# A change to a kernel

A Trainium2 kernel in Tile for eight cores. Each change is traced through the code before it is run; then its result is given, and at the end why.

## The inputs

From the reference program:

~~~python
D_MODEL = 1024
BATCH = 1
SEQ = 1024
DEPTH = 1
RET_HEADS = 4
RET_HEAD_DIM = 128
RET_WIDTH = RET_HEADS * RET_HEAD_DIM
RET_CHUNK = 128
SWA_Q_HEADS = 8
SWA_KV_HEADS = 2
SWA_HEAD_DIM = 64
SWA_WIDTH = SWA_Q_HEADS * SWA_HEAD_DIM
SWA_KV_WIDTH = SWA_KV_HEADS * SWA_HEAD_DIM
WINDOW = 128
MIX_WIDTH = RET_WIDTH + SWA_WIDTH
IN_COLS = 4 * RET_WIDTH + SWA_WIDTH + 2 * SWA_KV_WIDTH
ROPE_THETA = 10000.0
PEER_HEADS = 8
PEER_N_KEYS = 128
PEER_N_EXPERTS = PEER_N_KEYS * PEER_N_KEYS
PEER_QUERY_DIM = 256
PEER_HALF = PEER_QUERY_DIM // 2
PEER_TOPK = 16
PEER_TOKEN_BLOCK = 128
LN_EPS = 1e-5
GN_EPS = 1e-6
ALPHA = (2.0 * DEPTH) ** 0.25
BETA = (8.0 * DEPTH) ** -0.25
NEG_INF = -1e30
kernel_name = "hymba_retnet_swa_peer_deepnorm"
_drawn_inputs = setup_float32
def setup_float32(seed: int = 0) -> dict:
    key = jax.random.key(0)
    ks = jax.random.split(key, 13)
    f32 = jnp.float32
    col_scale = jnp.concatenate([
        jnp.ones((2 * RET_WIDTH,), f32),
        jnp.full((RET_WIDTH,), BETA, f32),
        jnp.ones((RET_WIDTH,), f32),
        jnp.ones((SWA_WIDTH + SWA_KV_WIDTH,), f32),
        jnp.full((SWA_KV_WIDTH,), BETA, f32),
    ])
    x = jax.random.normal(ks[0], (BATCH, SEQ, D_MODEL), f32)
    w_in = jax.random.normal(ks[1], (DEPTH, D_MODEL, IN_COLS), f32) * (D_MODEL ** -0.5) * col_scale
    ret_gn_w = 1.0 + 0.02 * jax.random.normal(ks[2], (DEPTH, RET_WIDTH), f32)
    swa_sinks = 0.5 * jax.random.normal(ks[3], (DEPTH, SWA_Q_HEADS), f32)
    w_out = jax.random.normal(ks[4], (DEPTH, MIX_WIDTH, D_MODEL), f32) * (MIX_WIDTH ** -0.5) * BETA
    ln1_w = 1.0 + 0.02 * jax.random.normal(ks[5], (DEPTH, D_MODEL), f32)
    ln1_b = 0.02 * jax.random.normal(ks[6], (DEPTH, D_MODEL), f32)
    w_pq = jax.random.normal(ks[7], (DEPTH, D_MODEL, PEER_HEADS * PEER_QUERY_DIM), f32) * (D_MODEL ** -0.5)
    peer_sub_keys = jax.random.normal(ks[8], (DEPTH, PEER_HEADS, 2, PEER_N_KEYS, PEER_HALF), f32) * (PEER_HALF ** -0.5)
    peer_u = jax.random.normal(ks[9], (DEPTH, PEER_N_EXPERTS, D_MODEL), f32) * (D_MODEL ** -0.5) * BETA
    peer_v = jax.random.normal(ks[10], (DEPTH, PEER_N_EXPERTS, D_MODEL), f32) * BETA
    ln2_w = 1.0 + 0.02 * jax.random.normal(ks[11], (DEPTH, D_MODEL), f32)
    ln2_b = 0.02 * jax.random.normal(ks[12], (DEPTH, D_MODEL), f32)
    return {"x": x, "w_in": w_in, "ret_gn_w": ret_gn_w, "swa_sinks": swa_sinks, "w_out": w_out,
            "ln1_w": ln1_w, "ln1_b": ln1_b, "w_pq": w_pq, "peer_sub_keys": peer_sub_keys,
            "peer_u": peer_u, "peer_v": peer_v, "ln2_w": ln2_w, "ln2_b": ln2_b}
def setup_float32(seed=0):
    import zlib
    import numpy as np
    out = dict(_drawn_inputs(seed))
    spreads = {}
    factors = {'ret_gn_w': 5.7, 'swa_sinks': 8.0, 'ln2_w': 2.829, 'ln2_b': 2.887}
    for name, (base, spread) in spreads.items():
        noise = np.random.default_rng([zlib.crc32(name.encode()), seed]).standard_normal(out[name].shape)
        drawn = base * np.exp(spread * noise) if base else spread * noise
        out[name] = __import__('jax').numpy.asarray(drawn.astype(out[name].dtype))
    for name, factor in factors.items():
        out[name] = (out[name] * factor).astype(out[name].dtype)
    return out
def setup_inputs():
    return {k: jnp.asarray(v).astype(jnp.bfloat16) for k, v in setup_float32(0).items()}
~~~

## The kernel

This version passes the check below.

~~~python
import numpy as np
import ml_dtypes
import concourse.bass as bass
import concourse.tile as tile
from concourse import mybir
from concourse.kernels.custom_comms.mesh import (
    tile_mesh_allgather_device,
    tile_mesh_alltoall_device,
    tile_mesh_reducescatter_device,
)
F32 = mybir.dt.float32
BF = mybir.dt.bfloat16
U32 = mybir.dt.uint32
ALU = mybir.AluOpType
ACT = mybir.ActivationFunctionType
AX = mybir.AxisListType
GROUPS = [list(range(8))]
P = 128
ALPHA = 2.0 ** 0.25
LN_EPS = 1e-5
GN_EPS = 1e-6
CORES = ("core_a", "core_b", "hbm")
PAIR_ROWS = [16 // (a + 1) for a in range(16)]
PAIR_START = [sum(PAIR_ROWS[:a]) for a in range(16)]
NPAIR = sum(PAIR_ROWS)
NS = 32
ND = P - NS
def input_shard_spec():
    return {
        "peer_v": (None, CORES, None),
    }
def _tables():
    log_g = np.log(1.0 - 2.0 ** (-5.0 - np.arange(4, dtype=np.float64)))
    t = np.arange(P, dtype=np.float64)
    def rope(pos, d):
        inv = 1.0 / (10000.0 ** (np.arange(0, d, 2, dtype=np.float64) / d))
        ang = pos[:, None] * inv[None, :]
        c, s = np.cos(ang), np.sin(ang)
        return np.concatenate([c, c], 1), np.concatenate([-s, s], 1)
    tabs, masks = [], []
    for c in range(8):
        pos = c * P + t
        cr, sr = rope(pos, 128)
        cs, ss = rope(pos, 64)
        cp, sp = rope(pos - P, 64)
        sc = 64 ** -0.5
        vs = np.exp(-(t[:, None] + 1) * log_g[None, :]) * 128 ** -0.5
        send = np.broadcast_to(np.exp(-c * P * log_g)[None, :], (P, 4))
        recv = np.broadcast_to(np.exp(c * P * log_g)[None, :], (P, 4))
        mj = np.broadcast_to((np.arange(8) < c).astype(np.float64)[None, :], (P, 8))
        eps = GN_EPS * np.exp(-2 * (t[:, None] + 1) * log_g[None, :])
        tabs.append(np.concatenate([cr, sr, cs, ss, cs * sc, ss * sc, cp, sp, vs, send, recv, mj, eps], 1))
        rel = (t[:, None] + P) - np.arange(2 * P)[None, :]
        ok = (rel >= 0) & (rel < P)
        if c == 0:
            ok = ok & (np.arange(2 * P)[None, :] >= P)
        masks.append(np.where(ok, 0.0, -1e30))
    f32 = np.stack(tabs).astype(np.float32)
    mask = np.stack(masks).astype(ml_dtypes.bfloat16)
    iota = np.broadcast_to(np.arange(P)[None, :], (P, P))
    start = np.repeat(np.broadcast_to(np.array(PAIR_START)[None, :], (P, 16)), 2, axis=1)
    dstart = np.repeat(np.broadcast_to(np.diff(np.array(PAIR_START), prepend=0)[None, :], (P, 16)), 2, axis=1)
    iota2 = np.repeat(iota, 2, axis=1)
    sel = np.zeros((P, P))
    sel[np.arange(P) % 8, np.arange(P)] = 1.0
    cst = np.concatenate([np.eye(P), np.triu(np.ones((P, P))), iota2, start, dstart, sel], 1).astype(ml_dtypes.bfloat16)
    avg = (np.arange(P)[:, None] // 8 == np.arange(P)[None, :] // 8) / 8.0
    return f32, mask, cst, avg.astype(np.float32)
def bc(ap, axis, n):
    shape = list(ap.shape)
    shape.insert(axis, n)
    return ap.unsqueeze(axis).to_broadcast(shape)
def kernel(tc, ins, outs):
    nc = tc.nc
    x, w_in, w_out, w_pq = ins["x"][0], ins["w_in"][0], ins["w_out"][0], ins["w_pq"][0]
    keys, pu, pv = ins["peer_sub_keys"][0], ins["peer_u"][0], ins["peer_v"][0]
    out = outs[0][0]
    f32_np, mask_np, cst_np, avg_np = _tables()
    NT = f32_np.shape[2]
    t_f32 = nc.inline_tensor(f32_np, "t_f32")
    t_mask = nc.inline_tensor(mask_np, "t_mask")
    t_cst = nc.inline_tensor(cst_np, "t_cst")
    t_avg = nc.inline_tensor(avg_np, "t_avg")
    V, S, G, T = nc.vector, nc.scalar, nc.gpsimd, nc.tensor
    import contextlib
    with contextlib.ExitStack() as es:
        cp = es.enter_context(tc.sbuf_pool(name="cp", bufs=1))
        big = es.enter_context(tc.sbuf_pool(name="big", bufs=1))
        es1 = es.enter_context(contextlib.ExitStack())
        wk = es1.enter_context(tc.sbuf_pool(name="p1", bufs=1))
        p1 = wk
        ps = es.enter_context(tc.psum_pool(name="ps", bufs=1))
        def psum(tag, shape, dt=F32, bufs=2):
            return ps.tile(shape, dt, name=tag, tag=tag, bufs=bufs)
        pid = nc.sync.partition_id()
        prev = nc.sync.snap(nc.s_max(pid - 1, 0)) if hasattr(nc, "s_max") else None
        early = big.tile([P, 8192], BF, name="early", tag="hA")
        wgrp = {}
        for nm, lo, hi in (("rk", 512, 1024), ("rv", 1024, 1536), ("sq", 2048, 2560), ("rq", 0, 512), ("rg", 1536, 2048),
                           ("skv", 2560, 2816)):
            wgrp[nm] = (p1.tile([P, 8, hi - lo], BF, name="w_" + nm, tag="w_" + nm), lo, hi)
        wv = w_in.rearrange("(k p) c -> p k c", p=P)
        def load_win(nm):
            t, lo, hi = wgrp[nm]
            for k in range(0, 8, 4 if nm == "skv" else 2):
                kk = k + (4 if nm == "skv" else 2)
                nc.sync.dma_start(out=t[:, k:kk, :], in_=wv[:, k:kk, lo:hi])
        xo = p1.tile([P, 1024], BF, name="xo")
        nc.sync.dma_start(out=xo[:], in_=x[bass.ds(pid * P, P), :])
        cst = cp.tile([P, cst_np.shape[1]], BF, name="cst")
        nc.sync.dma_start(out=cst[:], in_=t_cst[:, :])
        ident, triu, iota2 = cst[:, 0:128], cst[:, 128:256], cst[:, 256:512].rearrange("p (i u) -> p i u", u=2)
        startT, dstartT, sel = cst[:, 512:544], cst[:, 544:576], cst[0:8, 576:704]
        iota16 = cst[:, 256:288]
        load_win("rk")
        tab = p1.tile([P, NT], F32, name="tab")
        nc.sync.dma_start(out=tab[:], in_=t_f32[bass.ds(pid, 1), :, :].rearrange("o p n -> p (o n)"))
        o = 0
        def tk(n):
            nonlocal o
            o += n
            return tab[:, o - n:o]
        cr, sr, cs, ss, csq, ssq, cpv, spv = tk(128), tk(128), tk(64), tk(64), tk(64), tk(64), tk(64), tk(64)
        vs, send, recv, mj, epsr = tk(4), tk(4), tk(4), tk(8), tk(4)
        load_win("rv")
        xp = p1.tile([P, 1024], BF, name="xp", tag="xp")
        nc.sync.dma_start(out=xp[:], in_=x[bass.ds(((pid + 7) % 8) * P, P), :])
        load_win("skv")
        maskb = p1.tile([P, 256], BF, name="maskb")
        nc.sync.dma_start(out=maskb[:], in_=t_mask[bass.ds(pid, 1), :, :].rearrange("o p n -> p (o n)"))
        sink = cp.tile([P, 8], BF, name="sink")
        nc.sync.dma_start(out=sink[:], in_=ins["swa_sinks"][0:1, :].to_broadcast([P, 8]))
        load_win("sq")
        load_win("rq")
        gnw = p1.tile([P, 512], BF, name="gnw")
        nc.sync.dma_start(out=gnw[:], in_=ins["ret_gn_w"][0:1, :].to_broadcast([P, 512]))
        load_win("rg")
        wout = p1.tile([P, 8, 1024], BF, name="wout")
        wov = w_out.rearrange("(k p) c -> p k c", p=P)
        for k in (4, 5, 6, 7, 0, 1, 2, 3):
            nc.sync.dma_start(out=wout[:, k, :], in_=wov[:, k, :])
        lnc = cp.tile([8, 4, 128], BF, name="lnc")
        for i, nm in enumerate(("ln1_w", "ln1_b", "ln2_w", "ln2_b")):
            nc.sync.dma_start(out=lnc[:, i, :], in_=ins[nm][0].rearrange("(k p) -> k p", p=P))
        UT = big.tile([P, 16, 8, 128], BF, name="UT", tag="UT")
        ust = []
        for i, nm in enumerate(("rk", "rv", "sq", "rq")):
            ust.append(p1.tile([P, 4, 1024], BF, name=f"ust{i}", tag="w_" + nm))
            for j in range(4):
                nc.sync.dma_start(out=ust[i][:, j, :], in_=pu[bass.ds(pid * 2048 + (4 * i + j) * P, P), :])
        keyn = p1.tile([P, 16, 128], BF, name="keyn", tag="w_skv")
        nc.sync.dma_start(out=keyn[:], in_=keys.rearrange("h q k d -> (h q k) d").rearrange("(p r) d -> p r d", p=P))
        avg = cp.tile([P, P], F32, name="avg")
        nc.sync.dma_start(out=avg[:], in_=t_avg[:, :])
        wpq = big.tile([P, 8, 2048], BF, name="wpq", tag="R3")
        wpv = w_pq.rearrange("(k p) c -> p k c", p=P)
        wpd = []
        for i in range(4):
            for k in range(0, 8, 2):
                wpd.append(nc.sync.dma_start(out=wpq[:, k:k + 2, 512 * i:512 * (i + 1)],
                                             in_=wpv[:, k:k + 2, 512 * i:512 * (i + 1)]))
        halfn = cp.tile([P, 16], F32, name="halfn")
        G.memset(halfn[:], -0.5)
        es_m = es1.enter_context(contextlib.ExitStack())
        ET = mybir.EngineType
        es_m.enter_context(tc.manual_schedule(engines={ET.PE, ET.DVE, ET.Activation}))
        def transpose8(dst, src_ap, eng, n=8):
            tp = psum("tp", [P, n, 128], BF)
            for k in range(n):
                T.transpose(tp[:, k, :], src_ap[:, k * 128:(k + 1) * 128], ident)
            if eng is S:
                S.copy(dst, tp[:])
            else:
                V.tensor_copy(dst, tp[:])
        def ut(i, eng):
            transpose8(UT[:, i, :, :], ust[i // 4][:, i % 4, :], eng)
        xT = p1.tile([P, 8, 128], BF, name="xT")
        transpose8(xT[:], xo[:], V)
        mI = p1.tile([P, 7, 128], BF, name="mI")
        for j in range(7):
            V.tensor_scalar(mI[:, j, :], ident, mj[:, j:j + 1], None, op0=ALU.mult)
        def proj(nm, src):
            t, lo, hi = wgrp[nm]
            pj = psum("pj", [P, 512], F32, bufs=3)
            for k in range(8):
                T.matmul(pj[:, 0:hi - lo], src[:, k, :], t[:, k, :], start=(k == 0), stop=(k == 7))
            return pj
        def rope(dst, src, H, D, ct, st, add=None):
            s4 = src.rearrange("p (h d) -> p h d", h=H)
            hd = D // 2
            t1 = wk.tile([P, H, D], F32, name="rp1", tag="rp1", bufs=2)
            t2 = wk.tile([P, H, D], F32, name="rp2", tag="rp2", bufs=2)
            V.tensor_tensor(t1[:], s4, bc(ct, 1, H), op=ALU.mult)
            V.tensor_tensor(t2[:, :, 0:hd], s4[:, :, hd:D], bc(st[:, 0:hd], 1, H), op=ALU.mult)
            V.tensor_tensor(t2[:, :, hd:D], s4[:, :, 0:hd], bc(st[:, hd:D], 1, H), op=ALU.mult)
            (add or G).tensor_tensor(dst.rearrange("p (h d) -> p h d", h=H), t1[:], t2[:], op=ALU.add)
        rk = p1.tile([P, 512], BF, name="rk")
        pj = proj("rk", xT)
        rope(rk[:], pj[:], 4, 128, cr, sr)
        vn = p1.tile([P, 4, 128], BF, name="vn")
        pj = proj("rv", xT)
        V.tensor_tensor(vn[:], pj[:].rearrange("p (h d) -> p h d", h=4), bc(vs, 2, 128), op=ALU.mult)
        kvp = psum("mm", [P, 512], bufs=3)
        for h in range(4):
            T.matmul(kvp[:, h * 128:(h + 1) * 128], rk[:, h * 128:(h + 1) * 128], vn[:, h, :], start=True, stop=True)
        kvm = p1.tile([P, 512], BF, name="kvm")
        V.tensor_tensor(kvm[:].rearrange("p (h d) -> p h d", h=4), kvp[:].rearrange("p (h d) -> p h d", h=4),
                        bc(send, 2, 128), op=ALU.mult)
        kva = early[:, 0:4096].rearrange("p (a b) -> p a b", a=8)
        tile_mesh_allgather_device(tc, kva, kvm[:], "R p f -> S p R f", replica_groups=GROUPS)
        qkT = p1.tile([P, 8, 128], BF, name="qkT")
        tp = psum("tp", [P, 8, 128], BF)
        for h in range(4):
            T.transpose(tp[:, h, :], rk[:, h * 128:(h + 1) * 128], ident)
        S.copy(qkT[:, 4:8, :], tp[:, 0:4, :])
        xpT = p1.tile([P, 8, 128], BF, name="xpT")
        transpose8(xpT[:], xp[:], S)
        sk = p1.tile([P, 2, 128], BF, name="sk")
        sv = p1.tile([P, 2, 128], BF, name="sv")
        for i, (src, ct, st) in enumerate(((xpT, cpv, spv), (xT, cs, ss))):
            pj = proj("skv", src)
            rope(sk[:, i, :], pj[:, 0:128], 2, 64, ct, st)
            S.copy(sv[:, i, :], pj[:, 128:256])
        sq = p1.tile([P, 512], BF, name="sq")
        pj = proj("sq", xT)
        rope(sq[:], pj[:], 8, 64, csq, ssq, V)
        skT = p1.tile([64, 2, 256], BF, name="skT")
        tp = psum("tp", [64, 8, 128], BF)
        for kvh in range(2):
            for i in range(2):
                T.transpose(tp[:, 2 * kvh + i, :], sk[:, i, kvh * 64:(kvh + 1) * 64], ident)
        S.copy(skT[:].rearrange("p k (i t) -> p (k i) t", i=2), tp[:, 0:4, :])
        mx = cp.tile([P, 8], F32, name="mx")
        nmx = cp.tile([P, 8], F32, name="nmx")
        sm = cp.tile([P, 8], F32, name="sm")
        pT = early[:, 6144:8192].rearrange("p (a b c) -> p a b c", a=8, b=2)
        pbs = {}
        def scores(hh):
            sp = psum("mm", [P, 2, 256], bufs=3)
            for j in range(2):
                h = 2 * hh + j
                T.matmul(sp[:, j, :], sqT[:, h, :], skT[:, h // 4, :], start=True, stop=False)
                T.matmul(sp[:, j, :], ident, maskb[:], start=False, stop=True)
            c = slice(2 * hh, 2 * hh + 2)
            V.tensor_reduce(mx[:, c], sp[:], axis=AX.X, op=ALU.max)
            V.tensor_tensor(mx[:, c], mx[:, c], sink[:, c], op=ALU.max)
            V.tensor_scalar(nmx[:, c], mx[:, c], -1.0, None, op0=ALU.mult)
            pb = wk.tile([P, 2, 256], BF, name="pb", tag="pb", bufs=4)
            for j in range(2):
                h = 2 * hh + j
                S.activation(pb[:, j, :], sp[:, j, :], ACT.Exp, bias=nmx[:, h:h + 1], accum_out=sm[:, h:h + 1])
            pbs[hh] = pb
        def ptrans(hh):
            tp = psum("tp", [P, 8, 128], BF)
            for j in range(2):
                for i in range(2):
                    T.transpose(tp[:, 2 * j + i, :], pbs[hh][:, j, i * 128:(i + 1) * 128], ident)
            V.tensor_copy(pT[:, 2 * hh:2 * hh + 2, :, :].rearrange("p a b t -> p (a b) t"), tp[:, 0:4, :])
        rq = p1.tile([P, 512], BF, name="rq")
        pj = proj("rq", xT)
        sqT = p1.tile([64, 8, 128], BF, name="sqT")
        tp = psum("tp", [64, 8, 128], BF)
        for h in range(8):
            T.transpose(tp[:, h, :], sq[:, h * 64:(h + 1) * 64], ident)
        V.tensor_copy(sqT[:], tp[:])
        rope(rq[:], pj[:], 4, 128, cr, sr, V)
        for hh in range(3):
            scores(hh)
        stp = psum("pj", [P, 512], bufs=3)
        for j in range(7):
            T.matmul(stp[:], mI[:, j, :], kva[:, j, :], start=(j == 0), stop=(j == 6))
        pjg = proj("rg", xT)
        tp = psum("tp", [P, 8, 128], BF)
        for h in range(4):
            T.transpose(tp[:, h, :], rq[:, h * 128:(h + 1) * 128], ident)
        V.tensor_copy(qkT[:, 0:4, :], tp[:, 0:4, :])
        st = p1.tile([P, 4, 128], BF, name="st")
        V.tensor_tensor(st[:], stp[:].rearrange("p (h d) -> p h d", h=4), bc(recv, 2, 128), op=ALU.mult)
        scores(3)
        scp = psum("mm", [P, 4, 128], bufs=3)
        for h in range(4):
            T.matmul(scp[:, h, :], qkT[:, 4 + h, :], qkT[:, h, :], start=True, stop=True)
        scT = p1.tile([P, 4, 128], BF, name="scT")
        V.tensor_tensor(scT[:], scp[:], bc(triu, 1, 4), op=ALU.mult)
        sg = p1.tile([P, 512], F32, name="sg")
        th = wk.tile([P, 512], F32, name="th", tag="rp1", bufs=2)
        ptrans(0)
        ptrans(1)
        es8 = cp.tile([P, 8], F32, name="es8")
        V.tensor_tensor(es8[:], sink[:], mx[:], op=ALU.subtract)
        S.activation(es8[:], es8[:], ACT.Exp)
        yp = psum("mm", [P, 4, 128], bufs=3)
        for h in range(4):
            T.matmul(yp[:, h, :], scT[:, h, :], vn[:, h, :], start=True, stop=False)
            T.matmul(yp[:, h, :], qkT[:, h, :], st[:, h, :], start=False, stop=True)
        S.activation(th[:], pjg[:], ACT.Tanh, scale=0.5)
        gs = cp.tile([P, 4, 6], F32, name="gs")
        ga = cp.tile([P, 4, 2], F32, name="ga")
        grs = cp.tile([P, 4], F32, name="grs")
        for h in range(4):
            V.bn_stats(gs[:, h, :], yp[:, h, :])
        V.tensor_scalar(th[:], th[:], 1.0, 0.5, op0=ALU.add, op1=ALU.mult)
        for h in range(4):
            V.bn_aggr(ga[:, h, :], gs[:, h, :])
        V.tensor_tensor(grs[:], ga[:, :, 1], epsr, op=ALU.add)
        G.tensor_tensor(grs[:], grs[:], halfn[:, 0:4], op=ALU.pow)
        V.tensor_tensor(sg[:], th[:], pjg[:], op=ALU.mult)
        G.tensor_tensor(sg[:], sg[:], gnw[:], op=ALU.mult)
        ptrans(2)
        ptrans(3)
        V.tensor_tensor(sm[:], sm[:], es8[:], op=ALU.add)
        V.reciprocal(sm[:], sm[:])
        for i in range(2):
            ut(i, S)
        ymix = p1.tile([P, 1024], BF, name="ymix", tag="xp")
        yo = psum("mm", [P, 512], bufs=3)
        for h in range(8):
            for i in range(2):
                T.matmul(yo[:, h * 64:(h + 1) * 64], pT[:, h, i, :], sv[:, i, (h // 4) * 64:(h // 4 + 1) * 64],
                         start=(i == 0), stop=(i == 1))
        yr = wk.tile([P, 4, 128], F32, name="yr", tag="rp2", bufs=2)
        V.tensor_tensor(ymix[:, 512:1024].rearrange("p (h d) -> p h d", h=8), yo[:].rearrange("p (h d) -> p h d", h=8),
                        bc(sm[:], 2, 64), op=ALU.mult)
        for h in range(4):
            V.tensor_scalar(yr[:, h, :], yp[:, h, :], ga[:, h, 0:1], grs[:, h:h + 1], op0=ALU.subtract, op1=ALU.mult)
        V.tensor_tensor(ymix[:, 0:512], yr[:].rearrange("p h d -> p (h d)"), sg[:], op=ALU.mult)
        yT = p1.tile([P, 8, 128], BF, name="yT", tag="xpT")
        r1 = cp.tile([P, 1024], F32, name="r1")
        ls = cp.tile([P, 2, 6], F32, name="ls")
        la = cp.tile([P, 2], F32, name="la")
        lr = cp.tile([P, 1], F32, name="lr")
        lnT = cp.tile([P, 2, 8], F32, name="lnT")
        po = [psum("pj", [P, 512], F32, bufs=3) for n in range(2)]
        ut(2, S)
        for half in (1, 0):
            tp = psum("tp", [P, 4, 128], BF)
            for k in range(4):
                kk = 4 * half + k
                T.transpose(tp[:, k, :], ymix[:, kk * 128:(kk + 1) * 128], ident)
            if half:
                S.copy(yT[:, 4:8, :], tp[:])
                ut(3, S)
            else:
                V.tensor_copy(yT[:, 0:4, :], tp[:])
        for n in range(2):
            for k in (4, 5, 6, 7, 0, 1, 2, 3):
                T.matmul(po[n][:], yT[:, k, :], wout[:, k, n * 512:(n + 1) * 512], start=(k == 4), stop=(k == 3))
        for n in range(2):
            rst = V.scalar_tensor_tensor(r1[:, n * 512:(n + 1) * 512], xo[:, n * 512:(n + 1) * 512], ALPHA, po[n][:],
                                   op0=ALU.mult, op1=ALU.add)
            V.bn_stats(ls[:, n, :], r1[:, n * 512:(n + 1) * 512])
            if n == 0:
                rst0 = rst
        tp = psum("tp", [P, 8, 128], BF)
        for i in range(2):
            T.transpose(tp[:, 0, i * 8:(i + 1) * 8], lnc[:, i, :], ident[0:8, 0:8])
        S.copy(lnT[:].rearrange("p a b -> p (a b)"), tp[:, 0, 0:16])
        for i in range(4, 7):
            ut(i, S)
        V.bn_aggr(la[:], ls[:].rearrange("p a b -> p (a b)"))
        V.tensor_scalar(lr[:], la[:, 1:2], LN_EPS, None, op0=ALU.add)
        G.tensor_tensor(lr[:], lr[:], halfn[:, 0:1], op=ALU.pow)
        xn = p1.tile([P, 1024], BF, name="xn", tag="sg")
        for n in range(2):
            V.tensor_scalar(xn[:, n * 512:(n + 1) * 512], r1[:, n * 512:(n + 1) * 512], la[:, 0:1], lr[:],
                            op0=ALU.subtract, op1=ALU.mult)
        hT = cp.tile([P, 8, 128], BF, name="hT")
        tph = [psum("tp", [P, 4, 128], BF) for i in range(2)]
        for k in range(8):
            T.transpose(tph[k // 4][:, k % 4, :], xn[:, k * 128:(k + 1) * 128], ident)
        for k in range(4):
            lasth = V.tensor_scalar(hT[:, k, :], tph[0][:, k, :], lnT[:, 0, k:k + 1], lnT[:, 1, k:k + 1],
                                    op0=ALU.mult, op1=ALU.add)
            S.activation(hT[:, k + 4, :], tph[1][:, k, :], ACT.Identity, scale=lnT[:, 0, k + 4:k + 5],
                         bias=lnT[:, 1, k + 4:k + 5])
        hA = big.tile([P, 8, 1024], BF, name="hA", tag="hA")
        tile_mesh_allgather_device(tc, hA[:], hT[:].rearrange("p k t -> p (k t)"), "R p f -> S p R f", replica_groups=GROUPS)
        hA4 = hA[:].rearrange("p r (k t) -> p r k t", k=8)
        mk = cp.tile([P, 2], BF, name="mk")
        mark = G.tensor_copy(mk[0:1, 0:1], hA[0:1, 7, 1023:1024])
        for i, d in enumerate(wpd):
            if i >= 4:
                tc.add_manual_dep(d.ins, (rst0 if i < 9 else lasth if i < 11 else mark).ins.name,
                                  mybir.DependencyInfo(mybir.DependencyClass.Sync, mybir.DependencyReason.DATA),
                                  reason="leave the queues to the exchange")
        nb1 = cp.tile([P, 1], F32, name="nb1")
        V.scalar_tensor_tensor(nb1[:], la[:, 0:1], -1.0, lr[:], op0=ALU.mult, op1=ALU.mult)
        keyT = cp.tile([P, 16, 128], BF, name="keyT")
        for i in range(2):
            transpose8(keyT[:].rearrange("p q (k r) -> p r (q k)", r=16)[:, 8 * i:8 * i + 8, :],
                       keyn[:, 8 * i:8 * i + 8, :].rearrange("p a b -> p (a b)"), S if i else V)
        for i in range(7, 16):
            ut(i, S if i % 2 else V)
        es_m.close()
        es1.close()
        p2 = es.enter_context(tc.sbuf_pool(name="p2", bufs=1, reuse_waits="tile"))
        wk = p2
        qT = p2.tile([P, 16, 128], BF, name="qT", tag="ob")
        hB = p2.tile([P, 1024], BF, name="hB")
        h4 = p2.tile([P, 8, 4, NS], BF, name="h4", tag="oa")
        V.tensor_copy(h4[:], bc(hT[:, :, ND:P], 2, 4))
        transpose8(hB[:].rearrange("p (k d) -> p k d", k=8), h4[:].rearrange("p k g t -> p (k g t)"), S)
        for b in range(4):
            pj = psum("pj", [P, 4, 128], F32, bufs=3)
            for j in range(4):
                hp = 4 * b + j
                for k in range(8):
                    T.matmul(pj[:, j, :], wpq[:, k, hp * 128:(hp + 1) * 128], hT[:, k, :], start=(k == 0), stop=(k == 7))
            qcopy = S.copy(qT[:, 4 * b:4 * b + 4, :], pj[:])
        sc = p2.tile([P, 16, 128], F32, name="sc", tag="sc")
        for b in range(4):
            pj = psum("mm", [P, 4, 128], F32, bufs=3)
            for j in range(4):
                hp = 4 * b + j
                T.matmul(pj[:, j, :], qT[:, hp, :], keyT[:, hp, :], start=True, stop=True)
            S.copy(sc[:, 4 * b:4 * b + 4, :], pj[:])
        lnp = psum("mm", [P, 4, 128], bufs=3)
        T.matmul(lnp[:], sel, lnc[:], start=True, stop=True)
        lnR = cp.tile([P, 4, 128], F32, name="lnR")
        S.copy(lnR[:], lnp[:])
        rn = S.activation(r1[:], r1[:], ACT.Identity, scale=lr[:], bias=nb1[:])
        tc.add_manual_dep(rn.ins if hasattr(rn, "ins") else rn, (qcopy.ins if hasattr(qcopy, "ins") else qcopy).name,
                          mybir.DependencyInfo(mybir.DependencyClass.NoSync, mybir.DependencyReason.DATA), reason="after the exchange")
        hdram = nc.dram_tensor("hdram", [1024 * P], F32)
        nc.sync.dma_start(out=hdram[:].rearrange("(p f) -> p f", p=P), in_=r1[:])
        hres = cp.tile([P, 8, 128], F32, name="hres")
        nc.sync.dma_start(out=hres[:], in_=hdram[:].rearrange("(j q f) -> q j f", q=P, f=128))
        G.tensor_tensor(hres[:], hres[:], bc(lnR[:, 0, :], 1, 8), op=ALU.mult)
        G.tensor_tensor(hres[:], hres[:], bc(lnR[:, 1, :], 1, 8), op=ALU.add)
        G.tensor_scalar(hres[:], hres[:], ALPHA, 0.0, op0=ALU.mult, op1=ALU.add)
        Vw = big.tile([P, 16, 1024], BF, name="Vw", tag="R3")
        for i in range(4):
            nc.sync.dma_start(out=Vw[:, 4 * i:4 * i + 4, :], in_=pv.rearrange("(i p) d -> p i d", p=P)[:, 4 * i:4 * i + 4, :])
        top = p2.tile([P, 16, 16], F32, name="top")
        idx = p2.tile([P, 16, 16], U32, name="idx")
        for hp in range(16):
            w2 = wk.tile([P, 128], F32, name="w2", tag="w2", bufs=2)
            V.max(top[:, hp, 0:8], sc[:, hp, :])
            V.max_index(idx[:, hp, 0:8], top[:, hp, 0:8], sc[:, hp, :])
            V.match_replace(w2[:], top[:, hp, 0:8], sc[:, hp, :], -3.0e38)
            V.max(top[:, hp, 8:16], w2[:])
            V.max_index(idx[:, hp, 8:16], top[:, hp, 8:16], w2[:])
        top4 = top[:].rearrange("p (h q) k -> p h q k", q=2)
        s1, s2 = top4[:, :, 0, :], top4[:, :, 1, :]
        cand = p2.tile([P, 8, NPAIR], F32, name="cand")
        for a in range(5):
            n, s0 = PAIR_ROWS[a], PAIR_START[a]
            V.tensor_tensor(cand[:, :, s0:s0 + n], s2[:, :, 0:n], s1[:, :, a:a + 1].to_broadcast([P, 8, n]), op=ALU.add)
        V.tensor_tensor(cand[:, :, 36:42].rearrange("p h (a b) -> p h a b", a=3), bc(s1[:, :, 5:8], 3, 2),
                        bc(s2[:, :, 0:2], 2, 3), op=ALU.add)
        V.tensor_tensor(cand[:, :, 42:50], s1[:, :, 8:16], s2[:, :, 0:1].to_broadcast([P, 8, 8]), op=ALU.add)
        tv = p2.tile([P, 8, 16], F32, name="tv")
        posi = p2.tile([P, 8, 16], U32, name="posi")
        for h in range(8):
            w3 = wk.tile([P, NPAIR], F32, name="w3", tag="w3", bufs=2)
            V.max(tv[:, h, 0:8], cand[:, h, :])
            V.max_index(posi[:, h, 0:8], tv[:, h, 0:8], cand[:, h, :])
            V.match_replace(w3[:], tv[:, h, 0:8], cand[:, h, :], -3.0e38)
            V.max(tv[:, h, 8:16], w3[:])
            V.max_index(posi[:, h, 8:16], tv[:, h, 8:16], w3[:])
        ge = p2.tile([P, 8, 16], F32, name="ge")
        gz = p2.tile([P, 8], F32, name="gz")
        V.tensor_tensor(ge[:], tv[:], tv[:, :, 0:1].to_broadcast([P, 8, 16]), op=ALU.subtract)
        S.activation(ge[:], ge[:], ACT.Exp)
        V.tensor_reduce(gz[:], ge[:], axis=AX.X, op=ALU.add)
        V.reciprocal(gz[:], gz[:])
        gate = p2.tile([P, 128], BF, name="gate")
        V.tensor_tensor(gate[:].rearrange("p (h j) -> p h j", h=8), ge[:], bc(gz[:], 2, 16), op=ALU.mult)
        idx2 = p2.tile([P, 16, 16, 2], BF, name="idx2")
        V.tensor_copy(idx2[:], bc(idx[:], 3, 2))
        idx2h = idx2[:].rearrange("p (h q) a u -> p h q (a u)", q=2)
        pos = p2.tile([P, 128], BF, name="pos")
        V.tensor_copy(pos[:], posi[:].rearrange("p h j -> p (h j)"))
        d1 = p2.tile([P, 8, 32], BF, name="d1")
        V.tensor_copy(d1[:, :, 0:2], idx2h[:, :, 0, 0:2])
        V.tensor_tensor(d1[:, :, 2:32], idx2h[:, :, 0, 2:32], idx2h[:, :, 0, 0:30], op=ALU.subtract)
        cmpt = p2.tile([P, 4096], BF, name="cmpt", tag="ob")
        cmp = cmpt[:, 0:2048].rearrange("p (m a u) -> p m a u", a=16, u=2)
        prod = p2.tile([P, 64, 16, 2], BF, name="prod", tag="oa")
        ib = p2.tile([P, 2, 128], BF, name="ib")
        stj = p2.tile([P, 128], BF, name="stj")
        tr = [cmpt[:, 4096 - 256 * n:4096 - 128 * n].rearrange("p (m a u) -> p m a u", a=n, u=2) for n in (8, 4, 2)]
        cmpf = cmp.rearrange("p m a u -> p m (a u)")
        cmph = cmp.rearrange("p (h m) a u -> p h m (a u)", h=8)
        prodf = prod[:].rearrange("p m a u -> p m (a u)")
        prodh = prod[:].rearrange("p (h m) a u -> p h m (a u)", h=8)
        def pairs(ap):
            return bc(ap.rearrange("p (m u) -> p m u", u=2), 2, 16)
        def total(dst):
            src = prod[:]
            for t in tr:
                V.tensor_tensor(t, src[:, :, 0::2, :], src[:, :, 1::2, :], op=ALU.add)
                src = t
            V.tensor_tensor(dst.rearrange("p (m u) -> p m u", u=2), src[:, :, 0, :], src[:, :, 1, :], op=ALU.add)
        V.tensor_tensor(cmp, pairs(pos[:]), bc(startT.rearrange("p (a u) -> p a u", u=2), 1, 64), op=ALU.is_ge)
        V.tensor_tensor(prodf, cmpf, bc(dstartT, 1, 64), op=ALU.mult)
        total(stj[:])
        bj = p2.tile([P, 128], BF, name="bj")
        V.tensor_tensor(bj[:], pos[:], stj[:], op=ALU.subtract)
        V.tensor_tensor(prodh, cmph, bc(d1[:], 2, 8), op=ALU.mult)
        total(ib[:, 0, :])
        V.tensor_tensor(cmp, pairs(bj[:]), bc(iota16.rearrange("p (a u) -> p a u", u=2), 1, 64), op=ALU.is_equal)
        V.tensor_tensor(prodh, cmph, bc(idx2h[:, :, 1, :], 2, 8), op=ALU.mult)
        total(ib[:, 1, :])
        ef = p2.tile([P, 128], F32, name="ef")
        eu = p2.tile([P, 128], U32, name="eu")
        eR = p2.tile([P, NS], U32, name="eR")
        V.scalar_tensor_tensor(ef[:], ib[:, 0, :], 128.0, ib[:, 1, :],
                               op0=ALU.mult, op1=ALU.add)
        V.tensor_copy(eu[:], ef[:])
        for g in range(4):
            nc.sync.dma_start(out=eR[g * NS:(g + 1) * NS, :], in_=eu[ND:P, g * NS:(g + 1) * NS])
        uacc = p2.tile([P, NS], F32, name="uacc")
        uact = p2.tile([P, NS], BF, name="uact")
        ag = p2.tile([P, 128], BF, name="ag")
        V.memset(ag[:], 0.0)
        kT = p2.tile([P, 3, 128], BF, name="kT")
        tp = psum("tp", [P, 8, 128], BF)
        T.transpose(tp[:, 0, :], ib[:, 0, :], ident)
        T.transpose(tp[:, 1, :], ib[:, 1, :], ident)
        T.transpose(tp[:, 2, :], gate[:], ident)
        V.tensor_copy(kT[:], tp[:, 0:3, :])
        NPC = 4
        TP = P // NPC
        Wr, sends = {}, {}
        gx = p2.tile([P, 4, 1024], BF, name="gx", tag="wr3")
        gts = {}
        def gather(lo, hi):
            for i in range(lo, hi):
                if i % 8 < 4:
                    gt = p2.tile([P, 1024], BF, name="gt", tag="gt", bufs=4)[:]
                else:
                    gt = gx[:, i % 4, :]
                G.indirect_dma_start(gt, None, pu[:, :], bass.IndirectOffsetOnAxis(eR[:, i:i + 1], 0))
                gts[i] = gt
        def dots(lo, hi):
            for i in range(lo, hi):
                gt = gts[i]
                if i < 24 or i % 2:
                    V.tensor_tensor(gt, gt, hB[:], op=ALU.mult)
                    S.activation(gt, gt, ACT.Copy, accum_out=uacc[:, i:i + 1])
                else:
                    V.scalar_tensor_tensor(gt, gt, 1.0, hB[:], op0=ALU.mult, op1=ALU.mult,
                                           accum_out=uacc[:, i:i + 1])
        def gelu_gathered():
            S.activation(uact[:], uacc[:], ACT.Gelu)
            for g in range(4):
                nc.sync.dma_start(out=ag[ND:P, g * NS:(g + 1) * NS], in_=uact[g * NS:(g + 1) * NS, :])
        def gathered_gates():
            V.tensor_tensor(ag[:], ag[:], gate[:], op=ALU.mult)
            tp = psum("tp", [P, 8, 128], BF)
            T.transpose(tp[:, 0, :], ag[:], ident)
            V.tensor_copy(kT[:, 2, ND:P], tp[:, 0, ND:P])
        def gate_block(c):
            wsend = wk.tile([P, 128, TP], BF, name="wsend", tag="sc")
            oa = wk.tile([P, TP // 2, 128, 2], BF, name="oa", tag="oa")
            ob = wk.tile([P, TP // 2, 128, 2], BF, name="ob", tag="ob")
            io = bc(iota2, 1, TP // 2)
            def kx(m):
                return bc(kT[:, m, c * TP:(c + 1) * TP].rearrange("p (t u) -> p t u", u=2), 2, 128)
            V.tensor_tensor(ob[:], io, kx(1), op=ALU.is_equal)
            V.tensor_tensor(oa[:], io, kx(0), op=ALU.is_equal)
            V.tensor_tensor(oa[:], oa[:], kx(2), op=ALU.mult)
            for t0 in range(0, TP, 4):
                wp = psum("mm", [P, 4, 128], F32, bufs=3)
                for u in range(4):
                    t = t0 + u
                    T.matmul(wp[:, u, :], ob[:, t // 2, :, t % 2], oa[:, t // 2, :, t % 2], start=True, stop=True)
                S.copy(wsend[:, :, t0:t0 + 4].rearrange("p i t -> p t i"), wp[:])
            sends[c] = wsend
        def send(c):
            Wr[c] = p2.tile([P, 8, 16 * TP], BF, name=f"wr{c}", tag=f"wr{c}")
            tile_mesh_alltoall_device(tc, Wr[c][:], sends[c][:].rearrange("p (s i) t -> p s (i t)", s=8), replica_groups=GROUPS)
        gG = p2.tile([P, 16, 8, ND], BF, name="gG")
        for i in range(16):
            for g in range(2):
                pj = psum("pj", [P, 512], F32, bufs=3)
                for k in range(8):
                    T.matmul(pj[:, 0:4 * ND].rearrange("p (r t) -> p r t", r=4), UT[:, i, k, :],
                             hA4[:, 4 * g:4 * g + 4, k, 0:ND], start=(k == 0), stop=(k == 7))
                S.activation(gG[:, i, 4 * g:4 * g + 4, :].rearrange("p r t -> p (r t)"), pj[:, 0:4 * ND], ACT.Gelu)
        late = big.tile([P, 8, 1024], BF, name="late", tag="hA")
        yall = big.tile([P, 8, 8, 128], BF, name="yall", tag="UT")
        ov = out.rearrange("(r j p) (c f) -> (p c) r j f", j=8, p=16, f=128)
        ams, parts, ffns, youts = {}, {}, {}, {}
        def mask(j):
            c, off = (16 * j) // TP, (16 * j) % TP
            w4 = Wr[c][:].rearrange("p r (i t) -> p i r t", i=16)[:, :, :, off:off + 16]
            am = late[:, 2 * (j % 2):2 * (j % 2) + 2, :].rearrange("p a (i r t) -> p (a i) r t", i=8, r=8)
            if 16 * j < ND:
                V.tensor_tensor(am, gG[:, :, :, 16 * j:16 * j + 16], w4, op=ALU.mult)
            else:
                V.tensor_copy(am, w4)
            ams[j] = am
        def down(j, mid=None):
            part = late[:, 4 + j % 4, :]
            for n in range(2):
                op = psum("pj", [P, 512], F32, bufs=3)
                for i in range(16):
                    T.matmul(op[:], ams[j][:, i, :, :].rearrange("p r t -> p (r t)"), Vw[:, i, n * 512:(n + 1) * 512],
                             start=(i == 0), stop=(i == 15))
                S.copy(part[:, n * 512:(n + 1) * 512], op[:])
                if n == 0 and mid:
                    mid()
            ffns[j] = p2.tile([P, 128], BF, name="ffn", tag="ffn", bufs=5)
            tile_mesh_reducescatter_device(tc, ffns[j][:], part, "R (S p) (c f) -> S (p c) f", sizes={"f": 128},
                                           replica_groups=GROUPS)
        nst = {}
        def norm2a(j):
            z = p2.tile([P, 128], F32, name="z", tag="z", bufs=3)
            st6 = p2.tile([P, 6], F32, name="st6", tag="st6", bufs=3)
            ma = p2.tile([P, 2], F32, name="ma", tag="ma", bufs=3)
            mv = p2.tile([P, 2], F32, name="mv", tag="mv", bufs=3)
            V.tensor_tensor(z[:], hres[:, j, :], ffns[j][:], op=ALU.add)
            V.bn_stats(st6[:], z[:])
            V.bn_aggr(ma[:], st6[:])
            V.scalar_tensor_tensor(ma[:, 1:2], ma[:, 0:1], ma[:, 0:1], ma[:, 1:2], op0=ALU.mult, op1=ALU.add)
            nst[j] = z, ma, mv
        def norm2b(j, yo_):
            z, ma, mv = nst[j]
            mp = psum("tp", [P, 2], F32)
            T.matmul(mp[:], avg[:], ma[:], start=True, stop=True)
            V.tensor_copy(mv[:], mp[:])
            nv = p2.tile([P, 1], F32, name="nv", tag="nv", bufs=2)
            V.scalar_tensor_tensor(nv[:], mv[:, 0:1], mv[:, 0:1], mv[:, 1:2], op0=ALU.mult, op1=ALU.subtract)
            V.tensor_scalar(nv[:], nv[:], -1.0, LN_EPS, op0=ALU.mult, op1=ALU.add)
            G.tensor_tensor(nv[:], nv[:], halfn[:, 0:1], op=ALU.pow)
            V.tensor_scalar(z[:], z[:], mv[:, 0:1], nv[:], op0=ALU.subtract, op1=ALU.mult)
            V.tensor_tensor(z[:], z[:], lnR[:, 2, :], op=ALU.mult)
            V.tensor_tensor(yo_, z[:], lnR[:, 3, :], op=ALU.add)
        def store(js, yout):
            ya = yall[:].rearrange("p a b f -> p (a b f)")[:, js[0] * 1024:(js[-1] + 1) * 1024].rearrange("p (r x) -> p r x", r=8)
            tile_mesh_allgather_device(tc, ya, yout[:].rearrange("p j f -> p (j f)"), "R p f -> S p R f",
                                       replica_groups=GROUPS, stream="out")
            for jj, j in enumerate(js):
                nc.sync.dma_start(out=ov[:, :, j, :], in_=ya.rearrange("p r (j f) -> p r j f", f=128)[:, :, jj, :])
        with tc.manual_schedule(engines={ET.DVE, ET.Pool, ET.PE, ET.Activation}):
            def dg(lo, hi):
                for i in range(lo, hi):
                    dots(i, i + 1)
                    if i + 8 < NS:
                        gather(i + 8, i + 9)
            def block(c):
                with tc.high_priority():
                    gate_block(c)
            def seq(*fs):
                def run():
                    for f in fs:
                        f()
                return run
            GR = [[0, 1, 2, 3], [4, 5], [6, 7]]
            youts = [p2.tile([P, len(js), 128], BF, name=f"yout{i}", tag=f"yout{i}") for i, js in enumerate(GR)]
            ysl = {j: youts[i][:, jj, :] for i, js in enumerate(GR) for jj, j in enumerate(js)}
            gather(0, 8)
            block(0)
            dg(0, 4)
            send(0)
            dg(4, 8)
            block(1)
            dg(8, 12)
            send(1)
            dg(12, 16)
            mask(0)
            mask(1)
            down(0)
            block(2)
            dg(16, 20)
            send(2)
            mask(2)
            down(1, lambda: dg(20, 24))
            dg(24, 28)
            mask(3)
            down(2, lambda: (dg(28, NS), gelu_gathered()))
            mask(4)
            down(3, gathered_gates)
            down(4, lambda: (block(3), send(3)))
            mask(5)
            for j in range(3):
                norm2a(j)
            down(5, lambda: [norm2b(j, ysl[j]) for j in range(3)])
            mask(6)
            mask(7)
            norm2a(3)
            down(6, lambda: (norm2b(3, ysl[3]), store(GR[0], youts[0])))
            norm2a(4)
            norm2a(5)
            down(7, lambda: (norm2b(4, ysl[4]), norm2b(5, ysl[5]), store(GR[1], youts[1])))
            for j in (6, 7):
                norm2a(j)
                norm2b(j, ysl[j])
            store(GR[2], youts[2])
~~~

## The check

Each version is built for the chip and then run in the instruction-level simulator with its race detector on. The run must end, and the outputs must be finite and agree with the reference within bounds. A version can fail by a data race, a semaphore race, a deadlock, NaN or inf, wrong values, a read of memory that it has not written, or a refusal by the build. The simulator fills memory that was never written with NaN and refuses most reads of bytes that still belong to an earlier tile. Tile gives a tile its slot at its first write; tiles of one tag take their slots in the order in which the code first writes them, while other ready work may be reordered; a deadlock over slots is found when the kernel is built.

## Change 1, to the kernel above

~~~diff
--- before.py
+++ after.py
@@ -137,7 +137,7 @@
         load_win("rg")
         wout = p1.tile([P, 8, 1024], BF, name="wout")
         wov = w_out.rearrange("(k p) c -> p k c", p=P)
-        for k in (4, 5, 6, 7, 0, 1, 2, 3):
+        for k in range(8):
             nc.sync.dma_start(out=wout[:, k, :], in_=wov[:, k, :])
         lnc = cp.tile([8, 4, 128], BF, name="lnc")
         for i, nm in enumerate(("ln1_w", "ln1_b", "ln2_w", "ln2_b")):
@@ -266,50 +266,49 @@
         rope(rq[:], pj[:], 4, 128, cr, sr, V)
         for hh in range(3):
             scores(hh)
+        tp = psum("tp", [P, 8, 128], BF)
+        for h in range(4):
+            T.transpose(tp[:, h, :], rq[:, h * 128:(h + 1) * 128], ident)
+        V.tensor_copy(qkT[:, 0:4, :], tp[:, 0:4, :])
         stp = psum("pj", [P, 512], bufs=3)
         for j in range(7):
             T.matmul(stp[:], mI[:, j, :], kva[:, j, :], start=(j == 0), stop=(j == 6))
-        pjg = proj("rg", xT)
-        tp = psum("tp", [P, 8, 128], BF)
-        for h in range(4):
-            T.transpose(tp[:, h, :], rq[:, h * 128:(h + 1) * 128], ident)
-        V.tensor_copy(qkT[:, 0:4, :], tp[:, 0:4, :])
+        scp = psum("mm", [P, 4, 128], bufs=3)
+        for h in range(4):
+            T.matmul(scp[:, h, :], qkT[:, 4 + h, :], qkT[:, h, :], start=True, stop=True)
         st = p1.tile([P, 4, 128], BF, name="st")
         V.tensor_tensor(st[:], stp[:].rearrange("p (h d) -> p h d", h=4), bc(recv, 2, 128), op=ALU.mult)
-        scores(3)
-        scp = psum("mm", [P, 4, 128], bufs=3)
-        for h in range(4):
-            T.matmul(scp[:, h, :], qkT[:, 4 + h, :], qkT[:, h, :], start=True, stop=True)
         scT = p1.tile([P, 4, 128], BF, name="scT")
         V.tensor_tensor(scT[:], scp[:], bc(triu, 1, 4), op=ALU.mult)
+        scores(3)
+        pjg = proj("rg", xT)
+        yp = psum("mm", [P, 4, 128], bufs=3)
+        for h in range(4):
+            T.matmul(yp[:, h, :], scT[:, h, :], vn[:, h, :], start=True, stop=False)
+            T.matmul(yp[:, h, :], qkT[:, h, :], st[:, h, :], start=False, stop=True)
+        es8 = cp.tile([P, 8], F32, name="es8")
+        V.tensor_tensor(es8[:], sink[:], mx[:], op=ALU.subtract)
         sg = p1.tile([P, 512], F32, name="sg")
         th = wk.tile([P, 512], F32, name="th", tag="rp1", bufs=2)
+        S.activation(th[:], pjg[:], ACT.Tanh, scale=0.5)
+        S.activation(es8[:], es8[:], ACT.Exp)
         ptrans(0)
         ptrans(1)
-        es8 = cp.tile([P, 8], F32, name="es8")
-        V.tensor_tensor(es8[:], sink[:], mx[:], op=ALU.subtract)
-        S.activation(es8[:], es8[:], ACT.Exp)
-        yp = psum("mm", [P, 4, 128], bufs=3)
-        for h in range(4):
-            T.matmul(yp[:, h, :], scT[:, h, :], vn[:, h, :], start=True, stop=False)
-            T.matmul(yp[:, h, :], qkT[:, h, :], st[:, h, :], start=False, stop=True)
-        S.activation(th[:], pjg[:], ACT.Tanh, scale=0.5)
         gs = cp.tile([P, 4, 6], F32, name="gs")
         ga = cp.tile([P, 4, 2], F32, name="ga")
         grs = cp.tile([P, 4], F32, name="grs")
         for h in range(4):
             V.bn_stats(gs[:, h, :], yp[:, h, :])
-        V.tensor_scalar(th[:], th[:], 1.0, 0.5, op0=ALU.add, op1=ALU.mult)
         for h in range(4):
             V.bn_aggr(ga[:, h, :], gs[:, h, :])
         V.tensor_tensor(grs[:], ga[:, :, 1], epsr, op=ALU.add)
         G.tensor_tensor(grs[:], grs[:], halfn[:, 0:4], op=ALU.pow)
-        V.tensor_tensor(sg[:], th[:], pjg[:], op=ALU.mult)
-        G.tensor_tensor(sg[:], sg[:], gnw[:], op=ALU.mult)
         ptrans(2)
         ptrans(3)
         V.tensor_tensor(sm[:], sm[:], es8[:], op=ALU.add)
         V.reciprocal(sm[:], sm[:])
+        V.scalar_tensor_tensor(th[:], th[:], 1.0, gnw[:], op0=ALU.add, op1=ALU.mult)
+        V.scalar_tensor_tensor(sg[:], pjg[:], 0.5, th[:], op0=ALU.mult, op1=ALU.mult)
         for i in range(2):
             ut(i, S)
         ymix = p1.tile([P, 1024], BF, name="ymix", tag="xp")
@@ -319,11 +318,12 @@
                 T.matmul(yo[:, h * 64:(h + 1) * 64], pT[:, h, i, :], sv[:, i, (h // 4) * 64:(h // 4 + 1) * 64],
                          start=(i == 0), stop=(i == 1))
         yr = wk.tile([P, 4, 128], F32, name="yr", tag="rp2", bufs=2)
+        for h in range(4):
+            V.scalar_tensor_tensor(yr[:, h, :], yp[:, h, :], ga[:, h, 0:1], sg[:, h * 128:(h + 1) * 128],
+                                   op0=ALU.subtract, op1=ALU.mult)
+        V.tensor_tensor(ymix[:, 0:512].rearrange("p (h d) -> p h d", h=4), yr[:], bc(grs[:], 2, 128), op=ALU.mult)
         V.tensor_tensor(ymix[:, 512:1024].rearrange("p (h d) -> p h d", h=8), yo[:].rearrange("p (h d) -> p h d", h=8),
                         bc(sm[:], 2, 64), op=ALU.mult)
-        for h in range(4):
-            V.tensor_scalar(yr[:, h, :], yp[:, h, :], ga[:, h, 0:1], grs[:, h:h + 1], op0=ALU.subtract, op1=ALU.mult)
-        V.tensor_tensor(ymix[:, 0:512], yr[:].rearrange("p h d -> p (h d)"), sg[:], op=ALU.mult)
         yT = p1.tile([P, 8, 128], BF, name="yT", tag="xpT")
         r1 = cp.tile([P, 1024], F32, name="r1")
         ls = cp.tile([P, 2, 6], F32, name="ls")
@@ -332,19 +332,19 @@
         lnT = cp.tile([P, 2, 8], F32, name="lnT")
         po = [psum("pj", [P, 512], F32, bufs=3) for n in range(2)]
         ut(2, S)
-        for half in (1, 0):
+        for half in (0, 1):
             tp = psum("tp", [P, 4, 128], BF)
             for k in range(4):
                 kk = 4 * half + k
                 T.transpose(tp[:, k, :], ymix[:, kk * 128:(kk + 1) * 128], ident)
             if half:
-                S.copy(yT[:, 4:8, :], tp[:])
+                V.tensor_copy(yT[:, 4:8, :], tp[:])
+            else:
+                S.copy(yT[:, 0:4, :], tp[:])
                 ut(3, S)
-            else:
-                V.tensor_copy(yT[:, 0:4, :], tp[:])
         for n in range(2):
-            for k in (4, 5, 6, 7, 0, 1, 2, 3):
-                T.matmul(po[n][:], yT[:, k, :], wout[:, k, n * 512:(n + 1) * 512], start=(k == 4), stop=(k == 3))
+            for k in range(8):
+                T.matmul(po[n][:], yT[:, k, :], wout[:, k, n * 512:(n + 1) * 512], start=(k == 0), stop=(k == 7))
         for n in range(2):
             rst = V.scalar_tensor_tensor(r1[:, n * 512:(n + 1) * 512], xo[:, n * 512:(n + 1) * 512], ALPHA, po[n][:],
                                    op0=ALU.mult, op1=ALU.add)
@@ -379,8 +379,8 @@
         mk = cp.tile([P, 2], BF, name="mk")
         mark = G.tensor_copy(mk[0:1, 0:1], hA[0:1, 7, 1023:1024])
         for i, d in enumerate(wpd):
-            if i >= 4:
-                tc.add_manual_dep(d.ins, (rst0 if i < 9 else lasth if i < 11 else mark).ins.name,
+            if i >= 6:
+                tc.add_manual_dep(d.ins, (lasth if i < 8 else mark).ins.name,
                                   mybir.DependencyInfo(mybir.DependencyClass.Sync, mybir.DependencyReason.DATA),
                                   reason="leave the queues to the exchange")
         nb1 = cp.tile([P, 1], F32, name="nb1")
@@ -536,7 +536,7 @@
         def dots(lo, hi):
             for i in range(lo, hi):
                 gt = gts[i]
-                if i < 24 or i % 2:
+                if i % 2:
                     V.tensor_tensor(gt, gt, hB[:], op=ALU.mult)
                     S.activation(gt, gt, ACT.Copy, accum_out=uacc[:, i:i + 1])
                 else:
@@ -620,14 +620,13 @@
             z, ma, mv = nst[j]
             mp = psum("tp", [P, 2], F32)
             T.matmul(mp[:], avg[:], ma[:], start=True, stop=True)
+            nv = p2.tile([P, 1], F32, name="nv", tag="nv", bufs=2)
             V.tensor_copy(mv[:], mp[:])
-            nv = p2.tile([P, 1], F32, name="nv", tag="nv", bufs=2)
             V.scalar_tensor_tensor(nv[:], mv[:, 0:1], mv[:, 0:1], mv[:, 1:2], op0=ALU.mult, op1=ALU.subtract)
             V.tensor_scalar(nv[:], nv[:], -1.0, LN_EPS, op0=ALU.mult, op1=ALU.add)
             G.tensor_tensor(nv[:], nv[:], halfn[:, 0:1], op=ALU.pow)
-            V.tensor_scalar(z[:], z[:], mv[:, 0:1], nv[:], op0=ALU.subtract, op1=ALU.mult)
-            V.tensor_tensor(z[:], z[:], lnR[:, 2, :], op=ALU.mult)
-            V.tensor_tensor(yo_, z[:], lnR[:, 3, :], op=ALU.add)
+            V.scalar_tensor_tensor(z[:], z[:], mv[:, 0:1], lnR[:, 2, :], op0=ALU.subtract, op1=ALU.mult)
+            V.scalar_tensor_tensor(yo_, z[:], nv[:], lnR[:, 3, :], op0=ALU.mult, op1=ALU.add)
         def store(js, yout):
             ya = yall[:].rearrange("p a b f -> p (a b f)")[:, js[0] * 1024:(js[-1] + 1) * 1024].rearrange("p (r x) -> p r x", r=8)
             tile_mesh_allgather_device(tc, ya, yout[:].rearrange("p j f -> p (j f)"), "R p f -> S p R f",
@@ -657,11 +656,11 @@
             send(0)
             dg(4, 8)
             block(1)
-            dg(8, 12)
+            dg(8, 11)
             send(1)
-            dg(12, 16)
             mask(0)
             mask(1)
+            dg(11, 16)
             down(0)
             block(2)
             dg(16, 20)
@@ -675,16 +674,17 @@
             down(3, gathered_gates)
             down(4, lambda: (block(3), send(3)))
             mask(5)
-            for j in range(3):
+            for j in range(4):
                 norm2a(j)
-            down(5, lambda: [norm2b(j, ysl[j]) for j in range(3)])
             mask(6)
+            down(5, lambda: [norm2b(j, ysl[j]) for j in range(4)])
             mask(7)
-            norm2a(3)
-            down(6, lambda: (norm2b(3, ysl[3]), store(GR[0], youts[0])))
+            store(GR[0], youts[0])
             norm2a(4)
             norm2a(5)
-            down(7, lambda: (norm2b(4, ysl[4]), norm2b(5, ysl[5]), store(GR[1], youts[1])))
+            down(6, lambda: (norm2b(4, ysl[4]), norm2b(5, ysl[5])))
+            store(GR[1], youts[1])
+            down(7)
             for j in (6, 7):
                 norm2a(j)
                 norm2b(j, ysl[j])
~~~

### Trace

1. The diff, hunk by hunk.
 - `wout` load order becomes `range(8)`; same tile and slices.
 - The retention block is reordered: `rq` transposes, `stp`, `scp`, `st`, `scT`, `scores(3)`, `pjg`, `yp`, `es8`, `th`. Tags "pj", "tp", "mm", "rp1".
 - `sg` becomes two DVE `scalar_tensor_tensor` instructions; the Pool multiply by `gnw` goes.
 - `yr` takes `sg` in, and `grs` is applied when `ymix[:, 0:512]` is written.
 - The `yT` halves run 0 then 1, the copy engines change, and the `po` k order is 0 to 7.
 - Manual dependencies on `wpd` start at i = 6, using `lasth` for 6 and 7, then `mark`.
 - `dots` uses the fused DVE form for every even i.
 - `norm2b` fuses its tail.
 - `dg(8, 12)` and `dg(12, 16)` become 8 to 11 and 11 to 16, with the masks between them.
 - The final schedule puts four `norm2a` calls before `down(5, ...)`, moves both stores out of the callbacks and calls `down(7)` without one.

2. `wout`: do readers still name loaded bytes? The k slices 0 to 7 are all loaded, and `po` reads the same slices. `start=(k == 0)` and `stop=(k == 7)` match the new first and last trip. Each `po[n]` is its own 2 KiB tile, so one group's clear does not reach the other. Closed by `for k in range(8)`.

3. Retention block, "mm" with 3 slots. First writes run `kvp, sp0, sp1, sp2, scp, sp3, yp, yo`.
 - `scp` needs sp0 free; its readers are the DVE `tensor_reduce` and the two ACT exponentials of `scores(0)`, issued earlier on in-order queues.
 - `sp3` needs sp1, and `yp` needs sp2, on the same reasoning.
 - `yo` needs `scp`, whose reader `scT` stands well before it on DVE.
 No cycle here.

4. "pj" with 3 slots: `rq`, `stp`, `pjg`, `po0`, `po1`. The `rq` product is read by its rope before the scores; `stp` by `st`; `pjg` by the tanh and by the `sg` line, both before `po`. "tp" with 2 slots: the transposes of `rq` wait on an earlier "tp" that DVE or ACT has already copied out in order. In the `yT` part the order is ut2, half 0, ut3, half 1; half 1 needs half 0's `S.copy`, which precedes `ut(3, S)`. Closed.

5. Do the data dependencies go forward in this block? PE runs `scp` after the copy into `qkT[:, 0:4, :]`, which DVE does after the V work of scores 0 to 2. `scp` matmuls wait on that copy only. `es8` reads all of `mx`, and `scores(3)` precedes it on DVE. ACT meets the tanh before `S.activation(es8[:], ...)`, and the tanh waits only on `pjg`. `ptrans(3)` reads `pbs[3]`, written by the ACT exponentials of `scores(3)`. Every wait points back.

6. Arithmetic and operands. `th` becomes (tanh + 1)·gnw, and `sg` becomes 0.5·pjg·th, which equals the old half-sum form times `gnw`. `yr` is (yp − mean)·sg, then times `grs` by `bc(grs[:], 2, 128)`, shape [P, 4, 128]: the same product in another order. In each DVE instruction at most one tensor comes from PSUM (`pjg` or `yp`), as the Trainium skill's PSUM page requires; `ga[:, h, 0:1]` is a pointer scalar. The output `sg` has its own slot, and `xn` with tag "sg" comes after its last reader. Closed.

7. `wpd`: d 4 and 5 now have no added wait. They write fresh slices of `wpq` and read an input. The rest wait on `lasth` or `mark`, the same instructions as before. `rst0` is still assigned and simply unread. Nothing read by the exchange is written by these DMAs. Closed as far as the printed lines go; the queue of the exchange's own transfers is not printed.

8. `dots`: for i = 0, `V.scalar_tensor_tensor(gt, gt, 1.0, hB[:], ..., accum_out=uacc[:, 0:1])`; for i = 1 the two-instruction form; for i = 30 as before. Each column of `uacc` is written once, and 32 columns are covered. The operands are SBUF tiles covering all partitions, starting in one quadrant, so the two-input hazard of the VectorE page does not arise.

9. `dg` split: dots 8, 9, 10 with gathers 16, 17, 18; then `send(1)`, masks 0 and 1; then dots 11 to 15 with gathers 19 to 23. Does gather 19 wait for something behind it? It takes the "gt" slot of gather 11, freed by dots 11, which DVE reaches after `mask(1)`. The masks use c = 0 and so wait on `send(0)`, issued earlier, and on `gG`. `block(2)` refills the single "sc" slot after `send(1)`. No cycle.

10. `norm2b` fusion: z becomes (z − mean)·w, then times `nv` plus bias. The same value as before. `nv` is created earlier but is first written in the same place. Closed.

11. Final schedule. `for j in range(4): norm2a(j)` stands before `down(5, lambda: [norm2b(j, ysl[j]) for j in range(4)])`. How many "z" tiles live at once? `norm2a` says `z = p2.tile([P, 128], F32, name="z", tag="z", bufs=3)`, and "st6", "ma" and "mv" also have `bufs=3`; no line of the diff alters them. By trips:
 - j = 0: z0 takes slot 0.
 - j = 1: z1 takes slot 1.
 - j = 2: z2 takes slot 2.
 - j = 3: the first write of z3 is `V.tensor_tensor(z[:], hres[:, j, :], ffns[j][:], op=ALU.add)` and needs a free slot.
 z0 is released only after its last accessor, `V.scalar_tensor_tensor(yo_, z[:], nv[:], ...)` in `norm2b(0)`.

12. Can that release come first? `norm2b(0)` is called inside `down(5)`, after the fourth `norm2a` and after `mask(6)`. Both the write of z3 and the read of z0 are on DVE, and the region is `tc.manual_schedule(engines={ET.DVE, ...})`, which keeps DVE in code order. So z3's write waits on an instruction behind it on its own engine. The same holds for "ma": `V.bn_aggr(ma[:], st6[:])` for j = 3 needs ma0, read by the avg matmul of `norm2b(0)`. "st6" is free in time, since its reader `bn_aggr` is in `norm2a`; "mv" is first written in `norm2b`, so it does not add to this.

13. Does the earlier arrangement show the limit? There `range(3)` filled three slots, then `norm2b` for 0 to 2 ran before `norm2a(3)`. Three slots fitted that exactly; four do not.

14. Remaining places. "ffn" has 5 slots: ffn5 needs ffn0, read by `norm2a(0)`, which comes before `down(5)`. After the cycle, `norm2a(4)` and `norm2a(5)` would find free slots once `norm2b` 0 to 3 had run. `store(GR[0], ...)` after `down(5)` reads a `yout` that all four `norm2b` have filled. `down(7)` with `mid=None` skips its callback.

15. Weighing. Retention, gating, the fused norms and the gather split all close. The one fault is certain on any schedule that keeps DVE in code order: the fourth "z" tile asks for a slot that only a later DVE instruction can free. A slot cycle of this kind is found when the kernel is built, so a deadlock is forecast before any value is computed.

Verdict before the run: it deadlocks (chance of passing: 3 in 100).

### Result

The version deadlocked.

~~~text
concourse.bass_interp.DeadlockException: Deadlock detected!
Tile tp_2235 (needed by I-2236, InstMatmult from kernel.py::622) is waiting for a slot of tag 'tp' (without tag= or offset=, a tile's tag is its name) of pool 'ps' (bufs=2); all of that tag's slots are held by tp_2217, tp_2226.
Tile z_2190 (needed by I-2194, InstTensorTensor from kernel.py::614) is waiting for a slot of tag 'z' (without tag= or offset=, a tile's tag is its name) of pool 'p2' (bufs=3); all of that tag's slots are held by z_2166, z_2174, z_2182.
If the tiles on a line above must be live at the same time, raise bufs= for their tag or give some of them another tag.
Core 0, ins I-2195, InstBNStats from kernel.py::615 deadlocked waiting for instruction I-2194, InstTensorTensor from kernel.py::614 to complete in instruction I-2195
Core 0, ins I-2196, InstBNStatsAggregate from kernel.py::616 deadlocked waiting for instruction I-2195, InstBNStats from kernel.py::615 to complete in instruction I-2196
Core 0, ins I-2197, InstTensorScalarPtr from kernel.py::617 deadlocked waiting for instruction I-2196, InstBNStatsAggregate from kernel.py::616 to complete in instruction I-2197
Core 0, ins I-2198, InstTensorCopy from kernel.py::593 deadlocked waiting for instruction I-2197, InstTensorScalarPtr from kernel.py::617 to start in instruction I-2198
Core 0, ins I-2220, InstTensorCopy from kernel.py::624 deadlocked waiting for instruction I-2198, InstTensorCopy from kernel.py::593 to start in instruction I-2220
Core 0, ins I-2221, InstTensorScalarPtr from kernel.py::625 deadlocked waiting for instruction I-2220, InstTensorCopy from kernel.py::624 to complete in instruction I-2221
Core 0, ins I-2222, InstTensorScalarPtr from kernel.py::626 deadlocked waiting for instruction I-2221, InstTensorScalarPtr from kernel.py::625 to complete in instruction I-2222
[cut]
~~~

## Trying a fix

Steps 11 and 12 found this fault. z_2190 at line 614 is the fourth "z"; z_2166, z_2174 and z_2182 belong to j = 0 to 2. The "tp" line, held by tp_2217 and tp_2226, follows from copies queued behind it. "ma" has the same shortage; "st6" and "mv" do not.

~~~diff
--- before.py
+++ after.py
@@ -608,7 +608,7 @@
         nst = {}
         def norm2a(j):
-            z = p2.tile([P, 128], F32, name="z", tag="z", bufs=3)
+            z = p2.tile([P, 128], F32, name="z", tag="z", bufs=4)
             st6 = p2.tile([P, 6], F32, name="st6", tag="st6", bufs=3)
-            ma = p2.tile([P, 2], F32, name="ma", tag="ma", bufs=3)
+            ma = p2.tile([P, 2], F32, name="ma", tag="ma", bufs=4)
             mv = p2.tile([P, 2], F32, name="mv", tag="mv", bufs=3)
             V.tensor_tensor(z[:], hres[:, j, :], ffns[j][:], op=ALU.add)
~~~

Four slots let all four norm2a calls finish before norm2b(0); z4 and ma4 come after the first releases. The two "tp" slots then drain in order. The cost is 512 + 32 bytes per partition. The printed pools sum to about 211392 of about 212800 bytes before the patch, so it should fit with about 900 left. An unprinted allocation or a fault hidden later in the run remains the main risk. Chance of passing: 88 in 100.

The patched version passed the check.

The run confirms that the added slots remove the build deadlock, and it completed the check, though the patched version was not run on a chip. The patch cures the fault, keeps the whole change and gives up 512 + 32 bytes per partition. "'ma' has the same shortage" is false: the avg matmul on PE frees ma0 without waiting for z3. The run does not isolate that hunk or verify the printed space sum.

## Why change 1 failed

A tile keeps its slot until its last accessor; with an engine held in code order, a first write cannot wait for a release behind it there. The message and the code give this rule. Before the change, `norm2b` for 0 to 2 stood ahead of `norm2a(3)`, so three "z" slots sufficed. A tag whose release is on another engine that can still advance, as "ma" is, closes no such cycle.

On a chip. The build stops while the instructions are being ordered, so no program exists and nothing reaches a chip.

The trace in hindsight. Steps 11 and 12 decided it, and the message confirms the "z" wait. The "ma" cycle of step 12 does not exist: PE keeps its own order and had gone past the matmul that frees ma0, since the "tp" tiles of the first two norm matmuls already held their slots while z3 was blocked. A fourth `bn_aggr` would only have waited for that matmul; the patched version raises the tag all the same. The "tp" wait in the message was not foreseen, and it follows from the "z" wait.

Step 13 holds. The patched version settles the doubts closed in steps 2 to 10 for the simulator, the remark on the exchange's unprinted queue in step 7 among them.

The verdict does not rest on the "ma" sentence of step 12. Two claims of step 5 leave out slots: the `scp` matmuls also wait for the slot of sp0, as step 3 says, and the tanh also waits for the "rp1" slot that the rope of `sq` releases with its DVE add. Both releases come earlier, so no cycle arises. The words "the same instructions as before" in step 7 are loose: before the change, transfers 6 to 8 waited on `rst0`, and 9 and 10 on `lasth`.

To carry over. When a change moves one more producer call ahead of the consumer that frees a rotating tag on an engine kept in code order, count the tiles live at once against that tag's `bufs`, for each tag written by the producer and read by the consumer. Then ask on which engine the release runs, and whether that engine can reach it.
